# A change to a kernel

A Trainium2 kernel in Tile for eight cores. Each change is traced through the code before it is run; then its result is given, and at the end why.

## The inputs

From the reference program:

~~~python
D_MODEL = 1024
BATCH = 1
SEQ = 256
DEPTH = 2
MIX_WIDTH = D_MODEL
DN_HEAD_DIM = 128
DN_WIDTH = D_MODEL // 2
DN_HEADS = DN_WIDTH // DN_HEAD_DIM
SB_HEAD_DIM = 64
SB_WIDTH = MIX_WIDTH - DN_WIDTH
SB_HEADS = SB_WIDTH // SB_HEAD_DIM
CONV_K = 4
CHUNK = 64
SB_BLOCK = 128
D_FF = 2816
N_EXPERTS = 8
TOP_K = 2
D_FF_EXPERT = 3584
N_DENSE = (DEPTH + 1) // 2
N_MOE = DEPTH // 2
EPS = 1e-6
IN_SPLITS = (DN_WIDTH, DN_WIDTH, DN_WIDTH, DN_WIDTH, DN_HEADS, DN_HEADS, SB_WIDTH, SB_WIDTH, SB_WIDTH)
P_IN = sum(IN_SPLITS)
kernel_name = "hybrid_deltanet_stickbreaking_moe"
_drawn_inputs = setup_float32
def setup_float32(seed: int = 0) -> dict:
    key = jax.random.key(0)
    ks = jax.random.split(key, 19)
    def normal(k, shape, scale):
        return jax.random.normal(k, shape, jnp.float32) * scale
    def gain(k, shape):
        return 1.0 + 0.05 * jax.random.normal(k, shape, jnp.float32)
    x = normal(ks[0], (BATCH, SEQ, D_MODEL), 1.0)
    norm_mix_pre = gain(ks[1], (DEPTH, D_MODEL))
    norm_mix_post = gain(ks[2], (DEPTH, D_MODEL))
    norm_ffn_pre = gain(ks[3], (DEPTH, D_MODEL))
    norm_ffn_post = gain(ks[4], (DEPTH, D_MODEL))
    w_in = normal(ks[5], (DEPTH, D_MODEL, P_IN), D_MODEL ** -0.5)
    conv_w = normal(ks[6], (DEPTH, CONV_K, 3 * DN_WIDTH), CONV_K ** -0.5)
    dn_a_log = jnp.log(jax.random.uniform(ks[7], (DEPTH, DN_HEADS), jnp.float32, 1.0, 16.0))
    dt = jnp.exp(jax.random.uniform(ks[8], (DEPTH, DN_HEADS), jnp.float32, math.log(1e-3), math.log(1e-1)))
    dn_dt_bias = dt + jnp.log(-jnp.expm1(-dt))
    dn_norm_w = gain(ks[9], (DEPTH, DN_HEAD_DIM))
    sb_norm_w = gain(ks[10], (DEPTH, SB_HEAD_DIM))
    w_out = normal(ks[11], (DEPTH, MIX_WIDTH, D_MODEL), MIX_WIDTH ** -0.5)
    ffn_w_gate = normal(ks[12], (N_DENSE, D_MODEL, D_FF), D_MODEL ** -0.5)
    ffn_w_up = normal(ks[13], (N_DENSE, D_MODEL, D_FF), D_MODEL ** -0.5)
    ffn_w_down = normal(ks[14], (N_DENSE, D_FF, D_MODEL), D_FF ** -0.5)
    router_w = normal(ks[15], (N_MOE, D_MODEL, N_EXPERTS), D_MODEL ** -0.5)
    moe_w_gate = normal(ks[16], (N_MOE, N_EXPERTS, D_MODEL, D_FF_EXPERT), D_MODEL ** -0.5)
    moe_w_up = normal(ks[17], (N_MOE, N_EXPERTS, D_MODEL, D_FF_EXPERT), D_MODEL ** -0.5)
    moe_w_down = normal(ks[18], (N_MOE, N_EXPERTS, D_FF_EXPERT, D_MODEL), D_FF_EXPERT ** -0.5)
    return {"x": x, "norm_mix_pre": norm_mix_pre, "norm_mix_post": norm_mix_post,
            "norm_ffn_pre": norm_ffn_pre, "norm_ffn_post": norm_ffn_post, "w_in": w_in,
            "conv_w": conv_w, "dn_a_log": dn_a_log, "dn_dt_bias": dn_dt_bias, "dn_norm_w": dn_norm_w,
            "sb_norm_w": sb_norm_w, "w_out": w_out, "ffn_w_gate": ffn_w_gate, "ffn_w_up": ffn_w_up,
            "ffn_w_down": ffn_w_down, "router_w": router_w, "moe_w_gate": moe_w_gate,
            "moe_w_up": moe_w_up, "moe_w_down": moe_w_down}
def setup_float32(seed=0):
    import zlib
    import numpy as np
    out = dict(_drawn_inputs(seed))
    spreads = {}
    factors = {}
    for name, (base, spread) in spreads.items():
        noise = np.random.default_rng([zlib.crc32(name.encode()), seed]).standard_normal(out[name].shape)
        drawn = base * np.exp(spread * noise) if base else spread * noise
        out[name] = __import__('jax').numpy.asarray(drawn.astype(out[name].dtype))
    for name, factor in factors.items():
        out[name] = (out[name] * factor).astype(out[name].dtype)
    return out
def setup_inputs():
    return {k: jnp.asarray(v).astype(jnp.bfloat16) for k, v in setup_float32(0).items()}
~~~

## The kernel

This version passes the check below. Parts that the changes do not touch are left out, as marked.

~~~python
import math
from concourse import mybir
import concourse.bass as bass
from concourse.kernels.custom_comms.mesh import tile_mesh_einops_device
A = mybir.AluOpType
F = mybir.ActivationFunctionType
BF = mybir.dt.bfloat16
HF = mybir.dt.float16
FP = mybir.dt.float32
I32 = mybir.dt.int32
SYNC = mybir.DependencyInfo(mybir.DependencyClass.Sync, mybir.DependencyReason.DATA)
MESH = ("core_a", "core_b", "hbm")
GROUPS = [list(range(8))]
T = 256
D = 1024
NEG = -30000.0
EPS = 1e-6
FF = 3584
HSCALE = 1.0 / 16.0
def input_shard_spec():
    return {
        "ffn_w_gate": (None, None, MESH),
        "ffn_w_up": (None, None, MESH),
        "ffn_w_down": (None, MESH, None),
        "moe_w_gate": (None, MESH, None, None),
        "moe_w_up": (None, MESH, None, None),
        "moe_w_down": (None, MESH, None, None),
    }
class Kernel:
    def __init__(self, tc, ins, outs):
        self.tc, self.nc, self.ins, self.out = tc, tc.nc, ins, outs[0]
        self.uid = 0
    def nm(self, base):
        self.uid += 1
        return f"{base}_{self.uid}"
    TAGS = {
# ... lines 37 to 40 left out
    def sb(self, tag, shape, dt, pool=None):
        return (pool or self.mix).tile(shape, dt, name=self.nm(tag), tag=self.TAGS.get(tag, tag) if pool is None else tag)
    def ps(self, shape=(128, 512), dt=FP):
        return self.psum.tile(list(shape), dt, name=self.nm("ps"), tag="ps")
    def mm(self, out, lhsT, rhs, start, stop):
        return self.nc.tensor.matmul(out, lhsT, rhs, start=start, stop=stop)
    def warm(self, n, rhs):
        k, cols = rhs.partition_size(), rhs.free_size()
        for _ in range(n):
            self.mm(self.scr[:, 0:cols], self.ident16[0:k], rhs, True, True)
    def act(self, out, in_, func, **kw):
        return self.nc.scalar.activation(out=out, in_=in_, func=func, **kw)
    def tt(self, out, a, b, op, eng=None):
        return (eng or self.nc.vector).tensor_tensor(out=out, in0=a, in1=b, op=op)
    def ts(self, out, a, s1, s2, op0, op1=None, eng=None):
        kw = dict(out=out, in0=a, scalar1=s1, scalar2=s2, op0=op0)
        if op1 is not None:
            kw["op1"] = op1
        return (eng or self.nc.vector).tensor_scalar(**kw)
    def stt(self, out, a, s, b, op0, op1):
        return self.nc.vector.scalar_tensor_tensor(out=out, in0=a, scalar=s, in1=b, op0=op0, op1=op1)
    def cp(self, out, in_, eng=None):
        return (eng or self.nc.vector).tensor_copy(out=out, in_=in_)
    def a2a(self, out, in_):
        tile_mesh_einops_device(self.tc, out, in_, rearrange="R p S f -> S p R f", replica_groups=GROUPS)
    def ag(self, out, in_):
        tile_mesh_einops_device(self.tc, out, in_, repeat="R p f -> S p R f", replica_groups=GROUPS)
    def queue_moe(self):
        wg, wu, wd = (self.ins[k][0, 0] for k in ("moe_w_gate", "moe_w_up", "moe_w_down"))
        q = []
        half = FF // 2
        for h in range(2):
            for k in range(8):
                for dst, src in ((self.mg, wg), (self.mu, wu)):
                    t = dst[k][h]
                    if t is not None:
                        q.append((lambda t=t: t[:], src[k * 128:(k + 1) * 128, h * half:(h + 1) * half]))
        self.pref = [x for x in q if x[0] is not None]
    def queue_late(self, pool):
        wu, wd = (self.ins[k][0, 0] for k in ("moe_w_up", "moe_w_down"))
        half = FF // 2
        for k in self.late_up:
            self.mu[k][1] = pool.tile([128, half], BF, name=f"mu{k}_1")
            self.pref.append((lambda t=self.mu[k][1]: t[:], wu[k * 128:(k + 1) * 128, half:]))
        self.md = [pool.tile([128, 1024], BF, name=f"md{k}") for k in range(28)]
        for k in range(28):
            self.pref.append((lambda t=self.md[k]: t[:], wd[k * 128:(k + 1) * 128, :]))
    def prefetch(self, n, anchor=None):
        for _ in range(min(n, len(self.pref))):
            dst, src = self.pref.pop(0)
            i = self.nc.sync.dma_start(out=dst(), in_=src)
            if anchor is not None:
                self.tc.add_manual_dep(i.ins, anchor.ins.name, SYNC, reason="prefetch pacing")
    def load_win(self, l):
        nc, big = self.nc, self.big
        w = big.tile([128, 8, 578], BF, name=f"win{l}", tag="win")
# ... lines 97 to 110 left out
    def load_wout(self, l, anchor=None):
        w = self.big.tile([128, 8, 1024], BF, name=f"wout{l}", tag="wout")
        src = self.ins["w_out"][l]
        for o in (0, 64):
            d = self.nc.sync.dma_start(out=w[o:o + 64], in_=src[8 * o:8 * o + 512, :].rearrange("(r p) n -> p r n", p=64))
            if anchor is not None:
                self.tc.add_manual_dep(d.ins, anchor.ins.name, SYNC, reason="prefetch pacing")
        return w
    def constants(self):
        nc, c = self.nc, self.const
        g = nc.gpsimd
        def t(name, n, dt):
            return c.tile([128, n], dt, name=name, tag=name)
# ... lines 124 to 130 left out
        nc.vector.memset(zerof[:], 0.0)
        def sel(out, in_, cmp, fill, step=1, base=0, cm=-1, pat=None):
            g.affine_select(out=out, in_=in_, pattern=pat or [[step, 128]], compare_op=cmp, fill=fill, base=base,
                            channel_multiplier=cm)
        self.identf = t("identf", 128, FP)
        sel(self.identf[:], onef[:], A.is_equal, 0.0)
        self.ident = t("ident", 128, BF)
        g.tensor_copy(out=self.ident[:], in_=self.identf[:])
        self.ident16 = t("ident16", 128, HF)
# ... lines 140 to 172 left out
    def params(self):
        nc, ins = self.nc, self.ins
        prn = self.const.tile([64, 128], BF, name="prn", tag="prn")
# ... lines 176 to 178 left out
        ad = self.const.tile([128, 2, 8], BF, name="ad", tag="ad")
# ... lines 180 to 182 left out
        self.prm = self.const.tile([128, 96], FP, name="prmT", tag="prmT")
# ... lines 184 to 186 left out
    def params2(self):
        nc, ins = self.nc, self.ins
        prm = self.const.tile([128, 128], BF, name="prm", tag="prm")
# ... lines 190 to 200 left out
    def params3(self, prm):
# ... lines 202 to 205 left out
        self.ad = self.const.tile([128, 2, 2], FP, name="adc", tag="adc")
# ... lines 207 to 209 left out
        self.negA = self.const.tile([128, 2], FP, name="negA", tag="negA")
# ... lines 211 to 213 left out
    def make_diag(self, l, eng):
        dq = self.const.tile([128, 4, 128], BF, name=f"dq{l}", tag=f"dq{l}")
        dk = self.const.tile([128, 4, 128], BF, name=f"dk{l}", tag=f"dk{l}")
        dv = self.const.tile([64, 4, 64], BF, name=f"dv{l}", tag=f"dv{l}")
        r = 4 * l
        for t, n, o in ((dk, 128, 72), (dq, 128, 64), (dv, 64, 80)):
            for j in range(4):
                self.ts(t[:, j, :], self.ident[0:n, 0:n], self.prm[0:n, o + r + j:o + r + j + 1], None, A.mult, eng=eng)
        return dq, dk, dv
    def rsqrt(self, out, in_, scale=1.0, post=None):
        t = self.sb("rsq%d" % in_.free_size(), [128, in_.free_size()], FP)
        n = in_.partition_size()
        self.act(t[0:n], in_, F.Ln, bias=self.eps[0:n, 0:1], scale=scale)
        return self.act(out, t[0:n], F.Exp, scale=-0.5)
    def colnorm(self, y):
        sq = self.sb("nsq", [128, 8, 32], BF)
        self.act(sq[:], y, F.Square)
        p = self.ps()
        for c in range(8):
            self.mm(p[:, 0:32], self.ones[:], sq[:, c, :], c == 0, c == 7)
        if self.scr is not None:
            self.warm(5, sq[:].rearrange("p c t -> p (c t)"))
        r = self.sb("nr", [128, 32], FP)
        self.rsqrt(r[:], p[:, 0:32], scale=1.0 / D)
        return r
    def wvec(self, row):
        return self.prm[:, row:row + 8].unsqueeze(2).to_broadcast([128, 8, 32])
    def residual(self, y, l, row):
        r = self.colnorm(y)
        yw = self.sb("yw", [128, 8, 32], FP)
        self.tt(yw[:], y, self.wvec(row + 8 * l), A.mult)
        self.tt(yw[:], yw[:], r[:].unsqueeze(1).to_broadcast([128, 8, 32]), A.mult)
        self.tt(self.x[:], self.x[:], yw[:], A.add)
    def prenorm(self, l, row, pool=None):
        r = self.colnorm(self.x[:])
        xw = self.sb("xw", [128, 8, 32], FP)
        self.tt(xw[:], self.x[:], self.wvec(row + 8 * l), A.mult)
        h = self.sb("hs", [128, 8, 32], HF, pool)
        self.tt(h[:], xw[:], r[:].unsqueeze(1).to_broadcast([128, 8, 32]), A.mult)
        return h
    def residual_prenorm(self, *a):
        with self.tc.manual_schedule(engines={mybir.EngineType.DVE}):
            return self.residual_prenorm_body(*a)
    def residual_prenorm_body(self, y, l, row, l2, row2, pool=None):
        b3 = [128, 8, 32]
        def colsum(p, src):
            for c in range(8):
                self.mm(p, self.ones[:], src[:, c, :], c == 0, c == 7)
# ... lines 262 to 295 left out
        h = self.sb("hs", b3, HF, pool)
# ... lines 297 to 301 left out
    def gather_h(self, h):
        hr = self.sb("hr", [128, 8, 8, 32], HF)
        self.warm(10, h[:].rearrange("p c t -> p (c t)"))
        self.ag(hr[:].rearrange("p r c t -> p r (c t)"), h[:].rearrange("p c t -> p (c t)"))
        return (lambda c: hr[:, :, c, :]), hr
    def relayout(self, hr, pool=None):
        hc = self.sb("hc", [128, 8, 8, 32], HF, pool)
        v = hr[:].rearrange("p r c t -> p c r t")
        self.cp(hc[:, 0:5], v[:, 0:5])
        self.act(hc[:, 5:8], v[:, 5:8], F.Copy)
        return hc[:].rearrange("p c r t -> p c (r t)")
    def mixer(self, *a):
        E = mybir.EngineType
        with self.tc.manual_schedule(engines={E.PE, E.DVE}):
            return self.mixer_body(*a)
    def mixer_body(self, l, w, hmov, hstat, loads):
        nc, mm = self.nc, self.mm
        V, S, G = nc.vector, nc.scalar, nc.gpsimd
        dq, dk, dv = self.diag[l]
        def bc2(m):
            return m[:].unsqueeze(1).to_broadcast([128, 2, 128])
        def v2(ap):
            return ap.rearrange("p (b n) -> p b n", b=2)
        def tok(ap):
            return ap.rearrange("p (s t) -> p s t", s=8)
        def proj(out, off):
            for c in range(8):
                last = mm(out, w[:, c, off:off + 128], hmov(c), c == 0, c == 7)
            return last
# ... lines 331 to 336 left out
        def sig(n, tag, shape):
            e = self.sb(tag, shape, FP)
            def step(i, src=None):
                if i == 0:
                    self.act(e[:], src, F.Exp, scale=-1.0)
                elif i == 1:
                    self.act(e[:], e[:], F.Ln, bias=1.0)
                else:
                    return self.act(e[:], e[:], F.Exp, scale=-1.0)
            return e, step
# ... lines 347 to 411 left out
        ngc = self.sb("ngc", [128, 2], FP)
        self.ts(ngc[:], pgn[:, 0:2], -1.0, None, A.mult)
        ekn, nstep = sig(1, "ekn", [128, 256])
        nstep(0, pkn[:, 0:256])
# ... lines 416 to 435 left out
        bk = self.sb("bk", [128, 2], FP)
        self.ts(bk[:], pgn[:, 4:6], EPS, None, A.add)
        V.reciprocal(out=bk[:], in_=bk[:])
        self.tt(bk[:], bk[:], beta[:], A.mult)
        Nd = self.sb("Nd", [128, 2, 128], HF)
        for b in range(2):
            sl = slice(128 * b, 128 * b + 128)
            self.stt(Nd[:, b], pG[:, sl], bk[:, b:b + 1], Dn[:, sl], A.mult, A.mult)
        self.cp(cq[:, 0, 4:260], pq[:, 0:256])
        lk = self.sb("lk", [128, 2], FP)
        self.act(lk[:], pgn[:, 4:6], F.Ln, bias=self.eps[:, 0:1])
        self.act(za[:], za[:], F.Exp, scale=-1.0)
        self.act(za[:], za[:], F.Ln, bias=1.0)
        P = self.sb("P1", [128, 2, 128], HF)
        self.tt(P[:], Nd[:], bc2(self.ident16), A.add, eng=G)
        pvz = self.scrpool.tile([128, 512], FP, name=self.nm("pvz"), tag="scr")
        for c in range(4):
# ... lines 453 to 456 left out
        for b in range(2):
            nc.tensor.transpose(pM[:, 128 * b:128 * b + 128], Nd[:, b], self.ident16[:])
        for c in range(4, 8):
            mm(pvz[:, 0:256], w[:, c, 256:384], hmov(c), False, c == 7)
        Md = self.sb("Md", [128, 2, 128], HF)
        self.cp(Md[:], v2(pM[:, 0:256]))
        base = self.sb("base", [128, 5, 2], FP)
        G.memset(base[:], 0.0)
        self.cp(base[:, 1, :], gg[:, 2:4])
        self.tt(base[:, 3, :], pgn[:, 2:4], ngc[:], A.add)
        self.cp(base[:, 4, :], pgn[:, 0:2])
        arg = self.sb("arg", [128, 5, 2], FP)
        self.tt(arg[:], self.cf[:].unsqueeze(2).to_broadcast([128, 5, 2]), lk[:].unsqueeze(1).to_broadcast([128, 5, 2]), A.mult)
        anc = self.tt(arg[:], arg[:], base[:], A.add)
        self.prefetch(loads[1] + loads[2], anc)
        sc = self.sb("sc", [128, 5, 2], FP)
        self.act(sc[:], arg[:], F.Exp)
        evs = [lambda o, i: self.act(o, i, F.Copy), self.cp]
        def level(n, parts, evac):
            out = self.sb(f"lv{n}", [128, 2, parts[0]], HF)
            for b in range(2):
                p = self.ps()
                parts[1](b, p)
                evac[b](out[:, b], p[:, 0:parts[0]])
            return out
        def lv1(b, p):
            mm(p[:, 0:128], Md[:, b], Nd[:, b], True, True)
            mm(p[:, 128:256], Nd[:, b], Md[:, b], True, True)
# ... lines 485 to 491 left out
        na = self.sb("na", [128, 2], FP)
        self.ts(na[:], sc[:, 1, :], -1.0, None, A.mult)
        R = self.sb("R", [128, 2, 192], HF)
        for b in range(2):
            self.ts(R[:, b, 0:128], kn[:, 128 * b:128 * b + 128], sc[:, 4, b:b + 1], None, A.mult, eng=G)
        Do = self.sb("Do", [128, 256], FP)
        self.tt(v2(Do[:]), v2(Di[:]), bc2(self.mNoff), A.mult)
        No = self.sb("No", [128, 2, 128], HF)
        for b in range(2):
            sl = slice(128 * b, 128 * b + 128)
            self.stt(No[:, b], pG[:, sl], bk[:, b:b + 1], Do[:, sl], A.mult, A.mult)
        self.cp(cv[:, 4:260], pvz[0:64, 0:256])
        pcv = self.ps()
        def lv2(b, p):
            N2, M2 = L1[:, b, 0:128], L1[:, b, 128:256]
            mm(p[:, 0:128], M2, N2, True, True)
            mm(p[:, 128:256], N2, M2, True, True)
            mm(p[:, 256:384], M2, P[:, b], True, False)
            mm(p[:, 256:384], self.ident16[:], P[:, b], False, True)
        L2 = level(2, (384, lv2), evs)
        for b in range(2):
# ... lines 513 to 520 left out
        s = self.sb("sps", [128, 384], HF)
        self.tt(s[:], zr[:], za[:], A.add)
        kd = self.sb("kd", [128, 2, 128], HF)
        for b in range(2):
            self.ts(kd[:, b, :], kn[:, 128 * b:128 * b + 128], sc[:, 3, b:b + 1], None, A.mult, eng=G)
        pr = self.ps()
        def lv3(b, p):
            N4, M4, P2 = L2[:, b, 0:128], L2[:, b, 128:256], L2[:, b, 256:384]
            mm(p[:, 0:128], N4, M4, True, True)
            mm(p[:, 128:256], M4, P2, True, False)
            mm(p[:, 128:256], self.ident16[:], P2, False, True)
        L3 = level(3, (256, lv3), evs)
        mm(pr[:, 0:256], self.revtri[:], s[:, 0:256], True, False)
        mm(pr[:, 128:256], self.ones[:], s[:, 256:384], False, False)
        mm(pr[:, 0:256], nskT[:, 0:128], sqT[:], False, False)
        mm(pr[:, 0:128], self.ident[:], self.spos[:], False, True)
        mm(pr[:, 256:384], self.revtri[:], s[:, 256:384], True, False)
        mm(pr[:, 256:384], nskT[:, 128:256], sqT[:, 128:256], False, False)
        mm(pr[:, 256:384], self.ident[:], self.spos[:], False, True)
        qs = self.sb("qs", [128, 256], HF)
        self.tt(qs[:], pcq[:, 0:256], eq[:], A.mult)
        sqq = self.sb("sqq", [128, 256], BF)
        self.tt(sqq[:], qs[:], qs[:], A.mult, eng=G)
        ev, vstep = sig(3, "ev", [128, 128])
        ez, zstep = sig(4, "ez", [64, 256])
        vstep(0, pcv[:, 0:128])
# ... lines 547 to 551 left out
        vs = self.sb("vs", [128, 128], FP)
        self.tt(vs[:], pcv[:, 0:128], ev[:], A.mult)
        for b in range(2):
            self.ts(R[:, b, 128:192], vs[:, 64 * b:64 * b + 64], sc[:, 0, b:b + 1], None, A.mult)
        pMo = self.ps((128, 1024), HF)
        for b in range(2):
            nc.tensor.transpose(pMo[:, 128 * b:128 * b + 128], No[:, b], self.ident16[:])
        psq = self.ps()
        Mo = self.sb("Mo", [128, 2, 128], HF)
        self.act(Mo[:], v2(pMo[:, 0:256]), F.Copy)
        def lv4(b, p):
            M8, P3 = L3[:, b, 0:128], L3[:, b, 128:256]
            mm(p[:, 0:128], M8, P3, True, False)
            mm(p[:, 0:128], self.ident16[:], P3, False, True)
        X = level(4, (128, lv4), evs)
        mm(psq[:, 0:256], self.ones[:], sqq[:], True, True)
        W = self.sb("W", [128, 384], HF)
        self.act(W[:], pr[:, 0:384], F.Exp, scale=-1.0)
        def lv5(b, p):
            mm(p[:, 0:128], Mo[:, b], X[:, b], True, True)
            mm(p[:, 128:256], X[:, b], Mo[:, b], True, True)
            mm(p[:, 256:448], X[:, b], R[:, b], True, True)
# ... lines 574 to 582 left out
        zw = self.sb("zw", [64, 256], FP)
        pb = self.ps()
        mm(pb[64:128, 0:256], svn[:, 0, :], W[:, 0:256], True, False)
        mm(pb[64:128, 128:256], svn[:, 1, :], W[:, 256:384], False, True)
        def lv6(b, p):
            EN, EM, R1 = L5[:, b, 0:128], L5[:, b, 128:256], L5[:, b, 256:448]
            mm(p[:, 0:128], EM, EN, True, True)
            mm(p[:, 128:320], EN, R1, True, False)
            mm(p[:, 128:320], self.ident16[:], R1, False, True)
        L6 = level(6, (320, lv6), evs)
        self.stt(zw[:], pvz[64:128, 0:256], self.prm[64:128, 90 + l:91 + l], ez[:], A.mult, A.mult)
# ... lines 594 to 601 left out
        for b in range(2):
            E2, R2 = L6[:, b, 0:128], L6[:, b, 128:320]
            pu, pw = self.ps(), self.ps()
            mm(pu[:, 0:64], E2, R2[:, 128:192], True, False)
            mm(pu[:, 0:64], self.ident16[:], R2[:, 128:192], False, True)
            mm(pw[:, 0:128], R2[:, 0:128], E2, True, False)
            mm(pw[:, 0:128], R2[:, 0:128], self.ident16[:], False, True)
            if b == 0:
                self.ts(vn[0:64, 0, :], pu[0:64, 0:64], sc[0:64, 1, b:b + 1], None, A.mult)
                self.ts(u[64:128, b], pu[64:128, 0:64], sc[64:128, 1, b:b + 1], None, A.mult)
            else:
                self.ts(u[:, b], pu[:, 0:64], sc[:, 1, b:b + 1], None, A.mult)
            self.act(wT[:, b], pw[:, 0:128], F.Copy)
        osq = self.sb("osq", [128, 256], BF)
        S16s = []
        S32 = None
        po = None
        def out(n):
            b, hh = n // 2, n % 2
            r = slice(64 * hh, 64 * hh + 64)
            o = po[0:64, 64 * hh:64 * hh + 64]
            q = slice(0, 64 + 64 * hh)
            mm(o, vn[q, b, :], aT[q, b, 64 * hh:64 * hh + 64], True, n == 0)
            if n:
                mm(o, S16s[n - 1][:], qd[:, 64 * n:64 * n + 64], False, True)
        def tk(ap):
            return ap.rearrange("p (s t) -> p s t", s=4)
        def finish(b):
            sl = slice(128 * b, 128 * b + 128)
            self.act(osq[0:64, sl], po[0:64, 0:128], F.Square)
            self.tt(send[0:64, 4 * b:4 * b + 4, 0, :], tk(po[0:64, 0:128]), tk(zw[:, sl]), A.mult)
            pos = self.ps()
            mm(pos[0:64, 0:128], self.ones[0:64, 0:64], osq[0:64, sl], True, True)
            self.act(send[0:64, 4 * b:4 * b + 4, 1, :], tk(pos[0:64, 0:128]), F.Copy)
        for n in range(4):
            b, hh = n // 2, n % 2
# ... lines 638 to 640 left out
            if n:
                pvn = self.ps()
                mm(pvn[:, 0:64], wT[:, b], S16s[-1][:], True, True)
                if n != 2:
                    out(n - 1)
                anc = self.stt(vn[r, b, :], pvn[r, 0:64], na[r, b:b + 1], u[r, b, :], A.mult, A.add)
                if n == 1:
                    self.prefetch(loads[3], anc)
            if n < 3:
# ... lines 650 to 655 left out
                if n == 0:
                    self.cp(S16[:], pS[:, 0:64])
                    self.cp(Sn[:], pS[:, 0:64])
                else:
                    gl = eB[:, 64 * n + 63:64 * n + 64]
                    self.stt(S16[:], S32[:], gl, pS[:, 0:64], A.mult, A.add)
                    if n < 2:
                        self.stt(Sn[:], S32[:], gl, pS[:, 0:64], A.mult, A.add)
                S32 = Sn
                S16s.append(S16)
# ... lines 666 to 668 left out
            if n == 0:
                self.act(osq[64:128], pb[64:128, 0:256], F.Square)
                mm(pb[64:128, 256:512], self.ones[64:128, 0:64], osq[64:128], True, True)
                rb = self.sb("rb", [128, 256], FP)
                t = self.sb("rbt", [128, 256], FP)
                self.act(t[64:128], pb[64:128, 256:512], F.Ln, bias=self.eps[64:128, 0:1], scale=1.0 / 64)
                self.act(rb[64:128], t[64:128], F.Exp, scale=-0.5)
            if n == 1:
                finish(0)
                self.stt(send[64:128, :, 0, :], tok(pb[64:128, 0:256]), self.prm[64:128, 88 + l:89 + l], tok(rb[64:128]), A.mult, A.mult)
            if n == 3:
                out(3)
                finish(1)
        self.scr = self.scrpool.tile([128, 512], FP, name=self.nm("scr"), tag="scr")
        self.warm(9, osq[:])
        return send
    def outproj(self, l, send, w):
# ... lines 686 to 688 left out
        r5 = recv[0:64].rearrange("p (j e) a t -> p j e a t", e=2)
        self.anchor = self.tt(ss[:], r5[:, :, 0, 1, :], r5[:, :, 1, 1, :], A.add)
        rs = self.sb("ors", [64, 4, 32], FP)
        lt = self.sb("olt", [64, 128], FP)
        self.act(lt[:], ss[:].rearrange("p j t -> p (j t)"), F.Ln, bias=self.eps[0:64, 0:1], scale=1.0 / 128)
        self.act(rs[:].rearrange("p j t -> p (j t)"), lt[:], F.Exp, scale=-0.5)
        pm = self.sb("pm", [128, 8, 32], HF)
        self.act(pm[64:128], recv[64:128, :, 0, :], F.Copy)
        p5 = pm[0:64].rearrange("p (j e) t -> p j e t", e=2)
        for e in range(2):
            self.tt(p5[:, :, e, :], r5[:, :, e, 0, :], rs[:], A.mult)
        py = self.ps()
# ... lines 701 to 704 left out
    def ffn(self, wg, wu, wd, hmov, started):
        nc = self.nc
        nc.scalar.preload_act_table_set("silu_and_others")
        hid = self.sb("hid", [128, 3, 256], HF)
        for j in range(3):
            n = 128 if j < 2 else 96
            p = self.ps()
            for i, w in ((0, wg), (1, wu)):
# ... lines 713 to 718 left out
            self.act(sg[0:n], p[0:n, 0:256], F.Silu)
            self.stt(hid[0:n, j, :], p[0:n, 256:512], HSCALE, sg[0:n], A.mult, A.mult)
        nc.scalar.preload_act_table_set("natural_log_exp_and_others")
        part = self.sb("part", [128, 8, 8, 32], HF)
        for c in range(8):
            p = self.ps()
            for j in range(3):
                n = 128 if j < 2 else 96
                self.mm(p[:, 0:256], wd[0:n, j, 128 * c:128 * c + 128], hid[0:n, j, :], j == 0, j == 2)
            i_ = p[:, 0:256].rearrange("p (s t) -> p s t", s=8)
            if c % 2:
                self.act(part[:, :, c, :], i_, F.Copy)
            else:
                self.cp(part[:, :, c, :], i_)
        return part
    def reduce_scatter(self, part, rr, scale, pool=None):
        self.a2a(rr, part)
        if self.scr is not None:
            self.warm(10, part[:, 7, :])
        p = self.ps()
        ident = self.ident16 if scale == 1.0 else self.id16s
        for r in range(8):
            last = self.mm(p[:, 0:256], ident[:], rr[:, r], r == 0, r == 7)
        self.anchor = last
        return p[:, 0:256].rearrange("p (c t) -> p c t", c=8)
    def moe(self, *a):
        E = mybir.EngineType
        with self.tc.manual_schedule(engines={E.PE, E.DVE}):
            return self.moe_body(*a)
    def moe_body(self, h, pool, psum):
        nc, tc, mm = self.nc, self.tc, self.mm
        V, S, G = nc.vector, nc.scalar, nc.gpsimd
        def sb(tag, shape, dt):
            return self.sb(tag, shape, dt, pool)
        self.queue_late(pool)
        t14 = pool.tile([128, 7168], BF, name="t14a", tag="t14")
        hr = t14[:, 0:2048].bitcast(HF).rearrange("p (r c t) -> p r c t", r=8, c=8)
        self.ag(t14[:, 0:2048].bitcast(HF).rearrange("p (r f) -> p r f", r=8), h[:].rearrange("p c t -> p (c t)"))
        self.prefetch(2, self.anchor)
        gu = [psum.tile([128, 2, 256], FP, name=f"gu{i}") for i in range(3)]
        yp = [psum.tile([128, 2, 256], FP, name=f"yp{i}") for i in range(4)]
        misc = psum.tile([128, 512], FP, name="misc")
        for t in gu[0:2]:
            V.memset(t[:], 0.0)
        V.memset(gu[2][:], 0.0)
        self.scr = yp[3][:].rearrange("p a n -> p (a n)")
        self.warm(5, h[:].rearrange("p c t -> p (c t)"))
        lg = misc[:, 0:18].rearrange("p (b e) -> p b e", b=2)
        hc = t14[:, 2048:4096].bitcast(HF).rearrange("p (c r t) -> p c r t", c=8, r=8)
        v = hr.rearrange("p r c t -> p c r t")
        self.prefetch(100, self.cp(hc[:, 0:5], v[:, 0:5]))
        self.act(hc[:, 5:8], v[:, 5:8], F.Copy)
        hc = t14[:, 2048:4096].bitcast(HF).rearrange("p (c t) -> p c t", c=8)
        def hs(c, b):
            return hc[:, c, 128 * b:128 * b + 128]
        for b in range(2):
            for c in range(8):
                mm(lg[:, b, :], hs(c, b), self.rw[:, c, :], c == 0, c == 7)
        ls = sb("ls", [128, 2, 9], FP)
        self.cp(ls[:], lg)
        m8 = sb("m8", [128, 2, 8], FP)
        for b in range(2):
            V.max(out=m8[:, b, :], in_=ls[:, b, 0:8])
        own = ls[:, :, 8]
        selh = sb("selh", [128, 2], BF)
        self.tt(selh[:], own, m8[:, :, 1], A.is_ge)
        ptr = [yp[i][:].rearrange("p a n -> p (a n)").bitcast(HF) for i in range(2)]
        hn = t14[:, 4096:6144].bitcast(HF).rearrange("p (b d) -> p b d", b=2)
        for c in range(8):
            nc.tensor.transpose(ptr[0][:, 128 * c:128 * c + 128], hs(c, 0), self.ident16[:])
        mm(misc[:, 32:33], self.stri[:], selh[:, 0:1], True, True)
        mm(misc[:, 33:34], self.stri[:], selh[:, 1:2], True, False)
        mm(misc[:, 33:34], self.ones[:], selh[:, 0:1], False, True)
        mm(misc[:, 34:35], self.ones[:], selh[:, 0:1], True, False)
        mm(misc[:, 34:35], self.ones[:], selh[:, 1:2], False, True)
        for c in range(8):
            nc.tensor.transpose(ptr[1][:, 128 * c:128 * c + 128], hs(c, 1), self.ident16[:])
        d = sb("rd", [128, 2, 2], FP)
        sel = sb("sel", [128, 2], FP)
        self.tt(sel[:], own, m8[:, :, 1], A.is_ge)
        self.tt(d[:, 0, :], own, m8[:, :, 0], A.subtract)
        self.tt(d[:, 1, :], m8[:, :, 1], m8[:, :, 0], A.subtract)
        self.act(hn[:, 0, 0:512], ptr[0][:, 0:512], F.Copy)
        self.cp(hn[:, 0, 512:1024], ptr[0][:, 512:1024])
        pos = sb("pos", [128, 3], FP)
        self.cp(pos[:], misc[:, 32:35])
        Pm = sb("Pm", [128, 2, 256], HF)
        for b in range(2):
            self.ts(Pm[:, b, :], self.iota[:], pos[:, b:b + 1], sel[:, b:b + 1], A.is_equal, A.mult)
        self.act(hn[:, 1, 0:512], ptr[1][:, 0:512], F.Copy)
        self.act(hn[:, 1, 512:1024], ptr[1][:, 512:1024], F.Copy)
        ed = sb("red", [128, 2, 2], FP)
        self.act(ed[:], d[:], F.Exp)
        S.preload_act_table_set("silu_and_others")
        cnt = sb("cnt", [1, 1], I32)
        self.ts(cnt[:], pos[0:1, 2:3], 1.0, 256.0, A.max, A.min)
        xg = sb("xg", [128, 8, 256], BF)
        order = (2, 3, 0, 1)
        gate = sb("gate", [128, 2], FP)
        self.ts(ed[:, 1, :], ed[:, 1, :], 1.0, None, A.add)
        V.reciprocal(out=ed[:, 1, :], in_=ed[:, 1, :])
        self.tt(gate[:], ed[:, 0, :], ed[:, 1, :], A.mult)
        self.tt(gate[:], gate[:], sel[:], A.mult)
        for c in range(8):
            yb = yp[order[c // 2]]
            o = yb[:, c % 2, :]
            for b in range(2):
                mm(o, hn[:, b, 128 * c:128 * c + 128], Pm[:, b, :], b == 0, b == 1)
            if c in (1, 3):
                self.cp(xg[:, c - 1:c + 1, :], yb[:])
            elif c == 5:
                self.act(xg[:, c - 1:c + 1, :], yb[:], F.Copy)
            elif c == 6:
                self.cp(xg[:, 6, :], yb[:, 0])
            elif c == 7:
                self.act(xg[:, 7, :], yb[:, 1], F.Copy)
        Pg = sb("Pg", [128, 2, 256], BF)
        for b in range(2):
            self.ts(Pg[:, b, :], self.iota[:], pos[:, b:b + 1], gate[:, b:b + 1], A.is_equal, A.mult)
        reg = nc.tensor.shape_register(0)
        n = nc.tensor.value_load(cnt[0:1, 0:1], min_val=1, max_val=256)
        nc.tensor.move_shape([reg], [[(1, n)]])
        def dyn(ap):
            return ap.shape_from_register(reg)
        t14 = pool.tile([128, 7168], BF, name="t14b", tag="t14")
        hid = t14[:].rearrange("p (f n) -> p f n", f=28)
        PT = sb("PT", [128, 2, 256], BF)
        for f in range(28):
            t = gu[f % 3]
            h, o = f // 14, (f % 14) * 128
            for i, ws in ((0, self.mg), (1, self.mu)):
                for k in range(8):
                    mm(dyn(t[:, i, :]), ws[k][h][:, o:o + 128], dyn(xg[:, k, :]), k == 0, k == 7)
            sg = pool.tile([128, 256], BF, name=f"msg{f}", tag=f"msg{f % 3}")
            self.act(sg[:], t[:, 0, :], F.Silu)
            self.tt(hid[:, f, :], t[:, 1, :], sg[:], A.mult)
            if f == 2:
                zero = sb("zero", [1, 128], BF)
                V.memset(zero[:], 0.0)
                for t in yp:
                    mm(t[:].rearrange("p a n -> p (a n)"), zero[:], xg[0:1, 0:2, :].rearrange("p c t -> p (c t)"), True, False)
            if f == 4:
                mb = misc[:].bitcast(BF)
                for q in range(2):
                    for b in range(2):
                        nc.tensor.transpose(mb[:, 256 * q + 128 * b:256 * q + 128 * b + 128], Pg[:, b, 128 * q:128 * q + 128], self.ident[:])
                self.cp(PT[:], mb[:, 0:512].rearrange("p (q n) -> p q n", q=2))
        S.preload_act_table_set("natural_log_exp_and_others")
        def down(c, f):
            mm(dyn(yp[c // 2][:, c % 2, :]), self.md[f][:, 128 * c:128 * c + 128], dyn(hid[:, f, :]), False, f == 27 and c % 2 == 1)
        self.mw_close()
        fin = self.open_fin()
        xnat = self.xnat = self.sb("xn32", [32, 1024], FP, fin)
        for i in range(2):
            pb = misc if i else gu[1][:].rearrange("p a n -> p (a n)")
            for c in range(4):
                nc.tensor.transpose(pb[0:32, 128 * c:128 * c + 128], self.x[:, 4 * i + c, :], self.identf[:])
            self.cp(xnat[:, 512 * i:512 * i + 512], pb[0:32])
        fo = 22
        for f in range(fo):
            for c in range(8):
                down(c, f)
        yT = self.sb("xg", [128, 8, 256], BF, pool)
        t4 = self.sb("mtail", [128, 6144], BF, fin)
        yn = t4[:, 0:2048].rearrange("p (q d) -> p q d", q=2)
        part = t4[:, 2048:4096].bitcast(HF).rearrange("p (s c t) -> p s c t", s=8, c=8)
        ev = [lambda o, i: self.act(o, i, F.Copy), self.cp]
        for i in range(6):
            if i < 4:
                for f in range(fo, 28):
                    for e in range(2):
                        down(2 * i + e, f)
                for e in range(2):
                    ev[e](yT[:, 2 * i + e, :], yp[i][:, e, :])
            if 1 <= i < 5:
                j = i - 1
                pb = gu[i % 2][:].rearrange("p a n -> p (a n)").bitcast(BF)
                for e in range(2):
                    for q in range(2):
                        nc.tensor.transpose(pb[:, 256 * q + 128 * e:256 * q + 128 * e + 128], yT[:, 2 * j + e, 128 * q:128 * q + 128], self.ident[:])
                for q in range(2):
                    ev[q](yn[:, q, 256 * j:256 * j + 256], pb[:, 256 * q:256 * q + 256])
            if i >= 2:
                j = i - 2
                for e in range(2):
                    c = 2 * j + e
                    o = (gu[2][:].rearrange("p a n -> p (a n)"), misc)[e][:, 0:256]
                    for q in range(2):
                        mm(o, yn[:, q, 128 * c:128 * c + 128], PT[:, q, :], q == 0, q == 1)
                    ev[e](part[:, :, c, :], o.rearrange("p (s t) -> p s t", s=8))
        self.scr = yp[3][:].rearrange("p a n -> p (a n)")
        return t4[:, 2048:4096].bitcast(HF).rearrange("p (s f) -> p s f", s=8), t4[:, 4096:6144].bitcast(HF).rearrange("p (r f) -> p r f", r=8), fin
    def run(self):
        tc, nc, ins = self.tc, self.nc, self.ins
        self.pid_s = nc.sync.partition_id()
        self.pid_g = nc.gpsimd.partition_id()
        self.late_up = list(range(8))
        with tc.manual_schedule(engines={mybir.EngineType.Activation}), tc.tile_pool(name="const", bufs=1) as self.const:
            mw_cm = tc.tile_pool(name="mw", bufs=1, side="right")
            mw = mw_cm.__enter__()
            def wt(n, k, h):
                if n == "mu" and h == 1 and k in self.late_up:
                    return None
                return mw.tile([128, FF // 2], BF, name=f"{n}{k}_{h}")
            self.mg = [[wt("mg", k, h) for h in range(2)] for k in range(8)]
            self.mu = [[wt("mu", k, h) for h in range(2)] for k in range(8)]
            with (
                tc.tile_pool(name="big", bufs=1) as self.big,
                tc.tile_pool(name="mix", bufs=1) as self.mix,
                tc.tile_pool(name="scr", bufs=1, space=bass.MemoryType.PSUM) as self.scrpool,
                tc.tile_pool(name="ps", bufs=7, space=bass.MemoryType.PSUM) as self.psum,
            ):
                h = self.front()
            with (
                tc.tile_pool(name="moe", bufs=1, reuse_waits="tile") as pool,
                tc.tile_pool(name="ps2", bufs=1, space=bass.MemoryType.PSUM, reuse_waits="tile") as ps2,
            ):
                self.mw_close = lambda: mw_cm.__exit__(None, None, None)
                fin_cm = tc.tile_pool(name="fin", bufs=1, side="right", reuse_waits="tile")
                self.open_fin = fin_cm.__enter__
                part, rr, fin = self.moe(h, pool, ps2)
                self.tail(part, rr, fin, ps2)
                fin_cm.__exit__(None, None, None)
    def front(self):
        tc, nc, ins = self.tc, self.nc, self.ins
        xn = self.sb("xn", [128, 2, 1024], BF)
        for b in range(2):
            nc.scalar.dma_start(out=xn[:, b, :], in_=ins["x"][0, 128 * b:128 * b + 128, :])
        nc.scalar.preload_act_table_set("natural_log_exp_and_others")
        self.constants()
# ... lines 949 to 954 left out
        self.act(junk[:], xn[:, 0, :], F.Square, accum_out=ssx[:, 0:1])
        nc.vector.tensor_tensor_reduce(out=junk2[:], in0=xn[:, 1, :], in1=xn[:, 1, :], scale=1.0, scalar=0.0, op0=A.mult, op1=A.add,
                                       accum_out=ssx[:, 1:2])
        r0 = self.sb("r0", [128, 2], FP)
        self.rsqrt(r0[:], ssx[:], scale=1.0 / D)
        xs = self.sb("xs", [128, 2, 1024], HF)
        self.ts(xs[:, 0, :], xn[:, 0, :], r0[:, 0:1], None, A.mult)
        self.act(xs[:, 1, :], xn[:, 1, :], F.Copy, scale=r0[:, 1:2])
        hT = self.sb("hr", [128, 8, 256], HF)
        for q in range(4):
            pt = self.ps((128, 1024), HF)
            for c in range(2):
                for b in range(2):
                    cc = 2 * q + c
                    nc.tensor.transpose(pt[:, 256 * c + 128 * b:256 * c + 128 * b + 128], xs[:, b, 128 * cc:128 * cc + 128], self.ident16[:])
            for i in range(2):
                cc = 2 * q + i
                if q % 2 == 0:
                    self.act(hT[:, cc, :], pt[:, 256 * i:256 * i + 256], F.Copy, scale=self.prm[:, cc:cc + 1])
                else:
                    self.ts(hT[:, cc, :], pt[:, 256 * i:256 * i + 256], self.prm[:, cc:cc + 1], None, A.mult)
        xo = self.sb("xo", [32, 1024], BF)
        nc.sync.dma_start(out=xo[:], in_=ins["x"][0, bass.ds(self.pid_s * 32, 32), :])
        self.params3(prm)
        rwt = self.const.tile([128, 8, 9], BF, name="rw", tag="rw")
# ... lines 980 to 984 left out
        wg = self.big.tile([128, 8, 352], BF, name="fwg", tag="fwg")
        wu = self.big.tile([128, 8, 352], BF, name="fwu", tag="fwu")
        wd = self.big.tile([128, 3, 1024], BF, name="fwd", tag="fwd")
# ... lines 988 to 993 left out
        for c in range(8):
            nc.tensor.transpose(px[:, 32 * c:32 * c + 32], xo[:, 128 * c:128 * c + 128], self.ident[0:32, 0:32])
        self.x = self.sb("xT", [128, 8, 32], FP, self.const)
        self.cp(self.x[:], px[:, 0:256].rearrange("p (c t) -> p c t", c=8))
        send = self.mixer(0, w_in, lambda c: hT[:, c, :], lambda c, b: hT[:, c, 128 * b:128 * b + 128], (5, 0, 0, 0))
        w_in = self.load_win(1)
# ... lines 1000 to 1004 left out
        def started(inst):
            self.w_out1 = self.load_wout(1, inst)
            self.prefetch(2, inst)
        part = self.ffn(wg, wu, wd, hmov, started)
        w_out = self.w_out1
        rr = self.sb("rr", [128, 8, 256], HF)
        y = self.reduce_scatter(part[:].rearrange("p s c t -> p s (c t)"), rr[:], 1.0 / HSCALE)
        self.prefetch(2, self.anchor)
        h = self.residual_prenorm(y, 0, 48, 1, 0)
# ... lines 1014 to 1019 left out
        onef = self.const.tile([128, 128], FP, name="onef2", tag="onef2")
        nc.vector.memset(onef[:], 1.0)
        self.stri = self.const.tile([128, 128], BF, name="stri", tag="stri")
        nc.gpsimd.affine_select(out=self.stri[:], in_=onef[:], pattern=[[1, 128]], compare_op=A.is_gt, fill=0.0, base=0,
                                channel_multiplier=-1)
        self.iota = self.const.tile([128, 256], FP, name="iota", tag="iota")
        nc.gpsimd.iota(self.iota[:], pattern=[[1, 256]], base=0, channel_multiplier=0, allow_small_or_imprecise_dtypes=True)
        return h
    def tail(self, *a):
        E = mybir.EngineType
        with self.tc.manual_schedule(engines={E.PE, E.DVE}):
            self.tail_body(*a)
    def tail_body(self, part, rr, pool, ps2):
        nc = self.nc
        sb0 = self.sb
        self.sb = lambda tag, shape, dt, p=None: sb0(tag, shape, dt, p or pool)
        banks = iter(("gu0", "gu1", "gu2"))
        self.ps = lambda shape=(128, 512), dt=FP: ps2.tile(list(shape), dt, name=self.nm("psf"), tag=next(banks))
        y = self.reduce_scatter(part, rr, 1.0)
        sq = self.sb("tsq", [128, 8, 32], BF)
        self.act(sq[:], y, F.Square)
# ... lines 1041 to 1046 left out
        for c in range(8):
            nc.tensor.transpose(pt[:, 128 * c:128 * c + 128], yw[:, c, :], self.ident16[:])
        r = self.sb("tr", [32, 1], FP)
        self.rsqrt(r[:], p[0:32, 0:1], scale=1.0 / D)
        xn = self.sb("xnat", [32, 1024], BF)
        self.stt(xn[:], pt[:], r[:, 0:1], self.xnat[:], A.mult, A.add)
        xa = pool.tile([128, 8192], BF, name="xall", tag="xall")[0:32].rearrange("p (r d) -> p r d", r=8)
        self.ag(xa, xn[:])
        nc.sync.dma_start(out=self.out[0].rearrange("(r t) d -> t r d", t=32), in_=xa)
def kernel(tc, ins, outs):
    Kernel(tc, ins, outs).run()
~~~

## The check

Each version is built for the chip and then run in the instruction-level simulator with its race detector on. The run must end, and the outputs must be finite and agree with the reference within bounds. A version can fail by a data race, a semaphore race, a deadlock, NaN or inf, wrong values, a read of memory that it has not written, or a refusal by the build. The simulator fills memory that was never written with NaN and refuses most reads of bytes that still belong to an earlier tile. Tile gives a tile its slot at its first write; tiles of one tag take their slots in the order in which the code first writes them, while other ready work may be reordered; a deadlock over slots is found when the kernel is built. The race detector takes semaphore waits and drains, with what follows from them, as order. Queue order serves between TensorE's matmuls and transposes, except in the row-tile case below; on another engine it does not order a compute instruction's write after an earlier compute instruction's read, whatever the distance. It also counts as data races, when nothing orders them, two engines on one PSUM bank and 32-partition quadrant, reads included; two matmuls from different row tiles of one tiling mode into one bank and quadrant; and two Pool instructions in which different Q7 cores both read or both write the same 16 partitions, the cores being counted from each operand's start partition. A wait on an engine's compute instruction covers its earlier compute instructions. Most reads of SBUF or PSUM bytes last written under another tensor's name are refused, padding included.

## Change 1, to the kernel above

~~~diff
--- before.py
+++ after.py
@@ -762,7 +762,7 @@
             V.memset(t[:], 0.0)
         V.memset(gu[2][:], 0.0)
         self.scr = yp[3][:].rearrange("p a n -> p (a n)")
-        self.warm(5, h[:].rearrange("p c t -> p (c t)"))
+        self.warm(12, h[:].rearrange("p c t -> p (c t)"))
         lg = misc[:, 0:18].rearrange("p (b e) -> p b e", b=2)
         hc = t14[:, 2048:4096].bitcast(HF).rearrange("p (c r t) -> p c r t", c=8, r=8)
         v = hr.rearrange("p r c t -> p c r t")
@@ -782,7 +782,9 @@
         own = ls[:, :, 8]
         selh = sb("selh", [128, 2], BF)
         self.tt(selh[:], own, m8[:, :, 1], A.is_ge)
-        ptr = [yp[i][:].rearrange("p a n -> p (a n)").bitcast(HF) for i in range(2)]
+        def half(t, dt):
+            return t[:].rearrange("p a n -> p (a n)").bitcast(dt)
+        ptr = [half(yp[i], HF) for i in range(3)]
         hn = t14[:, 4096:6144].bitcast(HF).rearrange("p (b d) -> p b d", b=2)
         for c in range(8):
             nc.tensor.transpose(ptr[0][:, 128 * c:128 * c + 128], hs(c, 0), self.ident16[:])
@@ -792,46 +794,46 @@
         mm(misc[:, 34:35], self.ones[:], selh[:, 0:1], True, False)
         mm(misc[:, 34:35], self.ones[:], selh[:, 1:2], False, True)
         for c in range(8):
-            nc.tensor.transpose(ptr[1][:, 128 * c:128 * c + 128], hs(c, 1), self.ident16[:])
+            nc.tensor.transpose(ptr[1 + c // 4][:, 128 * (c % 4):128 * (c % 4) + 128], hs(c, 1), self.ident16[:])
         d = sb("rd", [128, 2, 2], FP)
         sel = sb("sel", [128, 2], FP)
         self.tt(sel[:], own, m8[:, :, 1], A.is_ge)
         self.tt(d[:, 0, :], own, m8[:, :, 0], A.subtract)
         self.tt(d[:, 1, :], m8[:, :, 1], m8[:, :, 0], A.subtract)
-        self.act(hn[:, 0, 0:512], ptr[0][:, 0:512], F.Copy)
-        self.cp(hn[:, 0, 512:1024], ptr[0][:, 512:1024])
+        self.act(hn[:, 0, :], ptr[0], F.Copy)
+        self.act(hn[:, 1, 0:512], ptr[1][:, 0:512], F.Copy)
         pos = sb("pos", [128, 3], FP)
         self.cp(pos[:], misc[:, 32:35])
         Pm = sb("Pm", [128, 2, 256], HF)
         for b in range(2):
             self.ts(Pm[:, b, :], self.iota[:], pos[:, b:b + 1], sel[:, b:b + 1], A.is_equal, A.mult)
-        self.act(hn[:, 1, 0:512], ptr[1][:, 0:512], F.Copy)
-        self.act(hn[:, 1, 512:1024], ptr[1][:, 512:1024], F.Copy)
+        self.cp(hn[:, 1, 512:1024], ptr[2][:, 0:512])
+        self.warm(3, h[:].rearrange("p c t -> p (c t)"))
         ed = sb("red", [128, 2, 2], FP)
         self.act(ed[:], d[:], F.Exp)
         S.preload_act_table_set("silu_and_others")
         cnt = sb("cnt", [1, 1], I32)
         self.ts(cnt[:], pos[0:1, 2:3], 1.0, 256.0, A.max, A.min)
         xg = sb("xg", [128, 8, 256], BF)
-        order = (2, 3, 0, 1)
         gate = sb("gate", [128, 2], FP)
-        self.ts(ed[:, 1, :], ed[:, 1, :], 1.0, None, A.add)
-        V.reciprocal(out=ed[:, 1, :], in_=ed[:, 1, :])
-        self.tt(gate[:], ed[:, 0, :], ed[:, 1, :], A.mult)
-        self.tt(gate[:], gate[:], sel[:], A.mult)
         for c in range(8):
-            yb = yp[order[c // 2]]
-            o = yb[:, c % 2, :]
+            yb = yp[(3, 2, 0, 1)[c // 2]] if c < 7 else None
+            o = yb[:, c % 2, :] if c < 7 else misc[:, 0:256]
             for b in range(2):
                 mm(o, hn[:, b, 128 * c:128 * c + 128], Pm[:, b, :], b == 0, b == 1)
-            if c in (1, 3):
+            if c in (1, 5):
                 self.cp(xg[:, c - 1:c + 1, :], yb[:])
-            elif c == 5:
+            elif c == 3:
                 self.act(xg[:, c - 1:c + 1, :], yb[:], F.Copy)
             elif c == 6:
-                self.cp(xg[:, 6, :], yb[:, 0])
+                self.cp(xg[:, 6, :], o)
             elif c == 7:
-                self.act(xg[:, 7, :], yb[:, 1], F.Copy)
+                self.act(xg[:, 7, :], o, F.Copy)
+            if c == 1:
+                self.ts(ed[:, 1, :], ed[:, 1, :], 1.0, None, A.add)
+                V.reciprocal(out=ed[:, 1, :], in_=ed[:, 1, :])
+                self.tt(gate[:], ed[:, 0, :], ed[:, 1, :], A.mult)
+                self.tt(gate[:], gate[:], sel[:], A.mult)
         Pg = sb("Pg", [128, 2, 256], BF)
         for b in range(2):
             self.ts(Pg[:, b, :], self.iota[:], pos[:, b:b + 1], gate[:, b:b + 1], A.is_equal, A.mult)
@@ -852,11 +854,6 @@
             sg = pool.tile([128, 256], BF, name=f"msg{f}", tag=f"msg{f % 3}")
             self.act(sg[:], t[:, 0, :], F.Silu)
             self.tt(hid[:, f, :], t[:, 1, :], sg[:], A.mult)
-            if f == 2:
-                zero = sb("zero", [1, 128], BF)
-                V.memset(zero[:], 0.0)
-                for t in yp:
-                    mm(t[:].rearrange("p a n -> p (a n)"), zero[:], xg[0:1, 0:2, :].rearrange("p c t -> p (c t)"), True, False)
             if f == 4:
                 mb = misc[:].bitcast(BF)
                 for q in range(2):
@@ -864,49 +861,65 @@
                         nc.tensor.transpose(mb[:, 256 * q + 128 * b:256 * q + 128 * b + 128], Pg[:, b, 128 * q:128 * q + 128], self.ident[:])
                 self.cp(PT[:], mb[:, 0:512].rearrange("p (q n) -> p q n", q=2))
         S.preload_act_table_set("natural_log_exp_and_others")
+        bank = [yp[i] for i in (0, 2, 3, 1)]
+        acc = [bank[c // 2][:, c % 2, :] for c in range(7)] + [gu[1][:, 0, :]]
         def down(c, f):
-            mm(dyn(yp[c // 2][:, c % 2, :]), self.md[f][:, 128 * c:128 * c + 128], dyn(hid[:, f, :]), False, f == 27 and c % 2 == 1)
+            mm(dyn(acc[c]), self.md[f][:, 128 * c:128 * c + 128], dyn(hid[:, f, :]), f == 0 and (c % 2 == 0 or c == 7),
+               f == 27 and (c % 2 == 1 or c == 6))
+        fo = 18
+        for f in range(fo):
+            for c in range(8):
+                down(c, f)
         self.mw_close()
         fin = self.open_fin()
         xnat = self.xnat = self.sb("xn32", [32, 1024], FP, fin)
         for i in range(2):
-            pb = misc if i else gu[1][:].rearrange("p a n -> p (a n)")
+            pb = misc if i else gu[2][:].rearrange("p a n -> p (a n)")
             for c in range(4):
                 nc.tensor.transpose(pb[0:32, 128 * c:128 * c + 128], self.x[:, 4 * i + c, :], self.identf[:])
             self.cp(xnat[:, 512 * i:512 * i + 512], pb[0:32])
-        fo = 22
-        for f in range(fo):
-            for c in range(8):
-                down(c, f)
         yT = self.sb("xg", [128, 8, 256], BF, pool)
         t4 = self.sb("mtail", [128, 6144], BF, fin)
         yn = t4[:, 0:2048].rearrange("p (q d) -> p q d", q=2)
         part = t4[:, 2048:4096].bitcast(HF).rearrange("p (s c t) -> p s c t", s=8, c=8)
         ev = [lambda o, i: self.act(o, i, F.Copy), self.cp]
-        for i in range(6):
-            if i < 4:
-                for f in range(fo, 28):
-                    for e in range(2):
-                        down(2 * i + e, f)
-                for e in range(2):
-                    ev[e](yT[:, 2 * i + e, :], yp[i][:, e, :])
-            if 1 <= i < 5:
-                j = i - 1
-                pb = gu[i % 2][:].rearrange("p a n -> p (a n)").bitcast(BF)
-                for e in range(2):
-                    for q in range(2):
-                        nc.tensor.transpose(pb[:, 256 * q + 128 * e:256 * q + 128 * e + 128], yT[:, 2 * j + e, 128 * q:128 * q + 128], self.ident[:])
+        def D(cs, e):
+            for f in range(fo, 28):
+                for c in cs:
+                    down(c, f)
+            if len(cs) == 2:
+                ev[e](yT[:, cs[0]:cs[0] + 2, :], bank[cs[0] // 2][:])
+            else:
+                ev[e](yT[:, cs[0], :], acc[cs[0]])
+        def TR(cs, t, e):
+            pb = half(t, BF)
+            m = len(cs)
+            for i, c in enumerate(cs):
                 for q in range(2):
-                    ev[q](yn[:, q, 256 * j:256 * j + 256], pb[:, 256 * q:256 * q + 256])
-            if i >= 2:
-                j = i - 2
-                for e in range(2):
-                    c = 2 * j + e
-                    o = (gu[2][:].rearrange("p a n -> p (a n)"), misc)[e][:, 0:256]
-                    for q in range(2):
-                        mm(o, yn[:, q, 128 * c:128 * c + 128], PT[:, q, :], q == 0, q == 1)
-                    ev[e](part[:, :, c, :], o.rearrange("p (s t) -> p s t", s=8))
-        self.scr = yp[3][:].rearrange("p a n -> p (a n)")
+                    nc.tensor.transpose(pb[:, 128 * (m * q + i):128 * (m * q + i) + 128], yT[:, c, 128 * q:128 * q + 128], self.ident[:])
+            ev[e](yn[:, :, 128 * cs[0]:128 * cs[0] + 128 * m], pb[:, 0:256 * m].rearrange("p (q d) -> p q d", q=2))
+        def SC(cs, o, e):
+            for i, c in enumerate(cs):
+                for q in range(2):
+                    mm(o[:, 256 * i:256 * i + 256], yn[:, q, 128 * c:128 * c + 128], PT[:, q, :], q == 0, q == 1)
+            m = len(cs)
+            ev[e](part[:, :, cs[0]:cs[0] + m, :], o[:, 0:256 * m].rearrange("p (c s t) -> p s c t", c=m, s=8))
+        D((0, 1), 0)
+        D((2, 3), 1)
+        TR((0, 1), gu[0], 1)
+        D((4, 5), 0)
+        TR((2, 3), gu[2], 0)
+        SC((0, 1), misc[:], 1)
+        D((6,), 0)
+        D((7,), 1)
+        TR((4, 5), gu[0], 1)
+        SC((2, 3), half(yp[0], FP), 0)
+        TR((6,), gu[2], 0)
+        TR((7,), yp[2], 1)
+        SC((4, 5), misc[:], 0)
+        SC((6,), half(yp[0], FP), 1)
+        SC((7,), half(yp[3], FP), 0)
+        self.scr = yp[1][:].rearrange("p a n -> p (a n)")
         return t4[:, 2048:4096].bitcast(HF).rearrange("p (s f) -> p s f", s=8), t4[:, 4096:6144].bitcast(HF).rearrange("p (r f) -> p r f", r=8), fin
     def run(self):
         tc, nc, ins = self.tc, self.nc, self.ins
~~~

### Trace

**Step 1. The hunks.**
- `warm(5…)` becomes `warm(12…)`: scratch matmuls into `yp3`.
- `half(t, dt)` is added; `ptr` has three views, over `yp0`, `yp1` and `yp2`.
- The transposes of batch 1 are split: c 0-3 into `yp1`, c 4-7 into `yp2`. The copies to `hn` change engine, and `warm(3, h)` is added.
- Gather: banks in order `yp3, yp2, yp0, yp1[:,0]`, then `misc[:, 0:256]` for c = 7. The gate arithmetic moves behind c = 1.
- The `zero` tile and its four bank-wide matmuls go.
- `down` writes `acc`: c 0/1 `yp0`, 2/3 `yp2`, 4/5 `yp3`, 6 `yp1[:,0]`, 7 `gu1[:,0]`, with new flags. `fo` is 18, and that part precedes `mw_close`.
- `xnat` uses `gu2` for `gu1`. The pipelined tail becomes `D`, `TR`, `SC`. The final scratch is `yp1`.

**Step 2. Names.** `def D` makes `D` local to `moe_body`. Would an earlier use of the constant be unbound? Nothing above it in `moe_body` names `D`; `rsqrt(..., scale=1.0 / D)` lies in other methods. The loop's `h, o = f // 14, ...` rebinds `h`, but `warm(3, h…)` is traced earlier. `half` is defined before all its calls.

**Step 3. Lifetime of `h` at the new `warm(3)`.** `front` returns `h`; the line that picks its pool is left out. The call reads `h` as `warm(12, h…)` and `self.ag(..., h[:]…)` do, but later, after `t14a`, `ls`, `m8` and `Pm` are written. If `h` lived in `mix`, its space could be contested by the `moe` pool. The printed `residual_prenorm_body(..., pool=None)` allows another pool for `h`, but which is unseen. This stays as a residual risk.

**Step 4. Transposes and copies.** `ptr[0]` is 1024 fp16 elements, 2048 bytes, one bank; c = 0..7 fills 0..1023, and `self.act(hn[:, 0, :], ptr[0]…)` reads exactly these. For batch 1, c = 3 ends at column 511 of `ptr[1]`; c = 4 begins at 0 of `ptr[2]` and c = 7 ends at 511. Both copies read 0:512. Every element of `hn` has a writer. The two-byte runs are even and word-aligned, so the transposes place each element at its own address.

**Step 5. Gather.** c = 0,1 use `yp3`, where PE queue order follows `warm`. c = 2,3 reuse `yp2` and Tile must wait for `cp(hn[:, 1, 512:1024], ptr[2]…)`; the copy is traced earlier, so it is a tracked dependency. c = 4,5 reuse `yp0` after the ACT copy; c = 6 reuses `yp1` after its ACT copy. c = 7 overwrites `misc` columns 0..255, including counts at 32:35, but `cp(pos[:], misc[:, 32:35])` comes earlier on the manually ordered DVE and PE must wait for it. Readers: c = 1 and 5 DVE pairs, c = 3 ACT pair, c = 6 DVE, c = 7 ACT. All eight slices of `xg` are written.

The gate arithmetic waits for ACT's `Exp`, which follows the `hn` copies on ACT. Nothing ACT needs for that comes from the gate, so there is no cycle. `Pg` follows `gate` in DVE order with Tile's waits.

**Step 6. Columns beyond n after the zero matmuls go.** `dyn` writes n columns, but evacuation reads 256. Is something stale or unwritten there? `yp3`, `yp2`, `yp0` hold gather results for both halves, and `yp1[:,0]` for c = 6. `Pm` is `(iota == pos) * sel`; columns at or beyond the count are zero, so these banks end in written zeros. For c = 7, `gu1` received `V.memset(t[:], 0.0)`, then only `dyn` writes; `xnat` no longer puts full-width transposes there. Its tail is also zero. All is finite, and `PT` multiplies those rows by zero as well. `yp1[:,1]` is never evacuated as a result. If n is clamped up to 1 from a zero count, column 0 of `xg` is zero.

**Step 7. Accumulation bits.** At f = 0: c = 0 has start True and clears the whole bank of `yp0`; c = 1 has start False, finds its bits clear and overwrites. c = 2/3 and 4/5 do the same in `yp2` and `yp3`. c = 6 starts `yp1`, c = 7 starts `gu1`. This is the idiom that the PSUM page of the Trainium skill allows: `first_mm` only on the first matmul in the bank × quadrant, disjoint columns for the other group. At f = 1..17 no flag is set, so all add. In `D`, f = 18..27 adds further; c = 0 never carries stop, but c = 1 stops the bank at f = 27, and the skill states that `last_mm` has no effect on the hardware. Singles c = 6 and c = 7 stop at f = 27.

Could another start clear an open bank? Between f = 0 and each `D`, PE touches `gu2`, `misc` (for `xnat`), `gu0` (`TR 0,1`), `gu2` and `misc`. None is an open accumulator. `gu1`'s last gate/up use is f = 25; its ACT and DVE reads precede `down(7, 0)` by Tile's dependency.

**Step 8. The reordered tail.** PE order: `D01, D23, TR01, D45, TR23, SC01, D6, D7, TR45, SC23, TR6, TR7, SC45, SC6, SC7`.
- `SC23` overwrites `yp0`, evacuated by `D01`.
- `TR7` overwrites `yp2`, evacuated by `D23`.
- `SC7` overwrites `yp3`, evacuated by `D45`.
- `gu0` is reused by `TR45` after DVE's `TR01`; `misc` by `SC45` after DVE's `SC01`; `gu2` by `TR6` after ACT's `TR23`.

ACT and DVE each run their copies in the same trace order, so every wait points backwards; no cycle forms among them.

**Step 9. Shapes.** `TR`, m = 2: column `128*(2q+i)`, then read as `(q d)` with d = 256: q0 holds c0, c1, q1 likewise, matching `yn[:, :, 128*cs0 : +256]`. m = 1 gives d = 128. `SC`, m = 2: 512 fp32, one bank, viewed `[p, s, c, t]` = [128, 8, 2, 32], equal to the `part` slice. Three free dims are what `relayout` also hands to both engines. Slices 0-7 of `yT`, `yn` and `part` each have a writer. No GpSimd operand lies in PSUM.

**Step 10. Slots and space.** `yT` takes tag `xg` again; its first write, in `D01`, waits for the old tile's gate/up readers, all earlier in PE order. `fin` opens after the 18 `down` rounds; these read `md` and `hid` from `pool`, not `mw`. `xnat` waits for `mw` readers, finished by f = 27. No tile is enlarged, and `zero` disappears. `tail_body` takes tags `gu0..gu2` when earlier accesses are traced; its `warm` into `yp1` waits for ACT's read of `acc[6]`.

**Step 11. Weighing.** No printed line leads to a certain fault. The riskiest new access is the evacuation of columns n..255 without the zero matmuls. It is closed by the 256-wide gather matmuls with `Pm` and by `gu1`'s memset. What remains is the unseen pool of `h` and the builder's handling of the half-bank start with register shapes. The forecast is a pass.

Verdict before the run: it passes the check (chance of passing: 85 in 100).

### Result

The version passed the check.

## Why change 1 passed

A near version read memory that it had not written, or went out of bounds:

~~~text
concourse.bass_interp.WorkerFailure: Worker process crashed during simulation: 1 (exit code 1), 2 (exit code 1), 3 (exit code 1), 4 (exit code 1), 5 (exit code 1), 6 (exit code 1), 7 (exit code 1), 8 (exit code 1)
Worker 1 raised RuntimeError: Attempt to read data for psum tensor yp1_1830 (id: 132) accessed memory that's potentially conflicting with
- ps_163_948 (line 44, id: 60)
- ps_278_1484 (line 44, 
~~~

From that version to this one:

~~~diff
--- before.py
+++ after.py
@@ -862,5 +862,6 @@
                 self.cp(PT[:], mb[:, 0:512].rearrange("p (q n) -> p q n", q=2))
         S.preload_act_table_set("natural_log_exp_and_others")
-        acc = [yp[c // 2][:, c % 2, :] for c in range(7)] + [gu[1][:, 0, :]]
+        bank = [yp[i] for i in (0, 2, 3, 1)]
+        acc = [bank[c // 2][:, c % 2, :] for c in range(7)] + [gu[1][:, 0, :]]
         def down(c, f):
             mm(dyn(acc[c]), self.md[f][:, 128 * c:128 * c + 128], dyn(hid[:, f, :]), f == 0 and (c % 2 == 0 or c == 7),
@@ -888,5 +889,5 @@
                     down(c, f)
             if len(cs) == 2:
-                ev[e](yT[:, cs[0]:cs[0] + 2, :], yp[cs[0] // 2][:])
+                ev[e](yT[:, cs[0]:cs[0] + 2, :], bank[cs[0] // 2][:])
             else:
                 ev[e](yT[:, cs[0], :], acc[cs[0]])
@@ -915,9 +916,9 @@
         SC((2, 3), half(yp[0], FP), 0)
         TR((6,), gu[2], 0)
-        TR((7,), yp[1], 1)
+        TR((7,), yp[2], 1)
         SC((4, 5), misc[:], 0)
         SC((6,), half(yp[0], FP), 1)
-        SC((7,), half(yp[2], FP), 0)
-        self.scr = yp[3][:].rearrange("p a n -> p (a n)")
+        SC((7,), half(yp[3], FP), 0)
+        self.scr = yp[1][:].rearrange("p a n -> p (a n)")
         return t4[:, 2048:4096].bitcast(HF).rearrange("p (s f) -> p s f", s=8), t4[:, 4096:6144].bitcast(HF).rearrange("p (r f) -> p r f", r=8), fin
     def run(self):
~~~

The weak place is the evacuation after the four `zero` matmuls are removed. `down` writes through `dyn`, only n columns, while `D` reads all 256 of each half. A pair therefore needs a bank whose two halves were both written earlier at full width under its own name.

The split transposes and the gather leave `yp[1]` only half written: `ptr[1]` takes fp16 columns 0 to 511, the first 1024 bytes, and gather c = 6 writes `yb[:, 0]`. Nothing writes `yp1[:,1]` before the `down` rounds. `bank = [yp[i] for i in (0, 2, 3, 1)]` keeps it right: the pairs take `yp0`, `yp2`, `yp3`, whose gather outputs cover both halves. `yp1` gets single c = 6, read by `acc[cs[0]]`; c = 7 uses `gu1[:,0]`, zeroed by `V.memset(t[:], 0.0)`.

The near version put c = 2, 3 in `yp[1]` and evacuated `yp[cs[0] // 2][:]`. Its message names a read of `yp1_1830` that conflicts with earlier `ps` tiles. That read is `D((2, 3), 1)`, over columns n to 255 of the second half: every other read of `yp1` there (the `hn` copy, gather c = 6, `TR((7,), yp[1], 1)`) takes only columns that full-width PE writes had filled. The deciding rule is the check's: most reads of SBUF or PSUM bytes last written under another tensor's name are refused, and this evacuation is such a read. In the kernel before the change that half was written three times over: by the transposes c = 4 to 7 of batch 1, by gather c = 7 into `yb[:, 1]` of `yp1`, and by the bank-wide `zero` matmuls.

The trace in hindsight. The forecast was right, and step 6 decided it: it found full-width gather writers for `yp0`, `yp2` and `yp3`, saw that `yp1` holds only c = 6 in its first half, and noted that `yp1[:,1]` is not evacuated. That is the very difference from the near version.



Step 3 rested on a left-out line, the pool of `h`; the result settles in the simulator that `warm(3)` reads it lawfully. Step 11's other doubt, the half-bank starts with register shapes, is settled there too. Step 10 leaned on `tail_body`, which is partly left out. Behaviour on a chip: not run.

To carry over. When a bank-wide zero write is removed before runtime-width matmuls, check for every full-width evacuation that each half it reads of that very bank was already written at full width under its own name.
